# Expert gather in the PEER stage: row-pair landing buffers raised from eight to nine, with the slot, semaphore and SBUF accounting that goes with it

A Trainium2 kernel in raw Bass, reviewed for correctness before it was run.

## The reference

~~~python
import math
import jax, jax.numpy as jnp
from jax import lax
import numpy as np
D_MODEL = 1024
BATCH = 1
SEQ = 128
DEPTH = 2
DEC_BATCH = 1
DEC_SEQ = 512
PAST_LEN = 128
GRID_W = 64
ATT_HEADS = 8
ATT_QK_DIM = 64
ATT_V_DIM = 2 * ATT_QK_DIM
ATT_QK_WIDTH = ATT_HEADS * 2 * ATT_QK_DIM
ATT_WIDTH = ATT_HEADS * ATT_V_DIM
ROPE_BASE = 10000.0
ROPE_AXIS_DIM = ATT_QK_DIM // 2
Q_BLOCK = 128
CONV_WIDTH = D_MODEL
CONV_K = 3
REC_HEADS = 8
REC_DK = 128
REC_DV = D_MODEL // REC_HEADS
REC_KW = REC_HEADS * REC_DK
REC_WIDTH = REC_HEADS * REC_DV
REC_CHUNK = 32
N_BRANCH = 3
PEER_HEADS = 8
PEER_N_KEYS = 128
PEER_N_EXPERTS = PEER_N_KEYS * PEER_N_KEYS
PEER_KEY_DIM = 256
PEER_HALF = PEER_KEY_DIM // 2
PEER_TOPK = 16
PEER_BLOCK = 128
LN_EPS = 1e-5
DEEPNORM_ALPHA = (2 * DEPTH) ** 0.25
DEEPNORM_BETA = (8 * DEPTH) ** -0.25
IN_SIZES = (ATT_QK_WIDTH, ATT_QK_WIDTH, ATT_WIDTH,
            CONV_WIDTH, CONV_WIDTH, CONV_WIDTH,
            REC_KW, REC_KW, REC_KW, REC_WIDTH, REC_WIDTH,
            N_BRANCH * D_MODEL)
W_IN_COLS = sum(IN_SIZES)
kernel_name = 'hybrid_diffusion_trunk_step'
def layer_norm(x, g, b):
    xf = x.astype(jnp.float32)
    mu = jnp.mean(xf, axis=-1, keepdims=True)
    var = jnp.mean(jnp.square(xf - mu), axis=-1, keepdims=True)
    return ((xf - mu) * lax.rsqrt(var + LN_EPS) * g.astype(jnp.float32) + b.astype(jnp.float32)).astype(x.dtype)
def rms_norm(x, g):
    xf = x.astype(jnp.float32)
    y = xf * lax.rsqrt(jnp.mean(jnp.square(xf), axis=-1, keepdims=True) + LN_EPS)
    return (y * g.astype(jnp.float32)).astype(x.dtype)
def split_cols(z):
    outs, start = [], 0
    for n in IN_SIZES:
        outs.append(z[..., start:start + n])
        start += n
    return outs
def rope_axial(x):
    T = x.shape[1]
    n_rows = T // GRID_W
    rows = jnp.repeat(jnp.arange(n_rows), GRID_W)
    cols = jnp.tile(jnp.arange(GRID_W), n_rows)
    freqs = ROPE_BASE ** (-jnp.arange(0, ROPE_AXIS_DIM, 2, dtype=jnp.float32) / ROPE_AXIS_DIM)
    def rot(xa, pos):
        ang = pos.astype(jnp.float32)[:, None] * freqs[None, :]
        cos, sin = jnp.cos(ang)[None, :, None, :], jnp.sin(ang)[None, :, None, :]
        xa = xa.astype(jnp.float32)
        x1, x2 = xa[..., :ROPE_AXIS_DIM // 2], xa[..., ROPE_AXIS_DIM // 2:]
        return jnp.concatenate([x1 * cos - x2 * sin, x1 * sin + x2 * cos], axis=-1)
    out = jnp.concatenate([rot(x[..., :ROPE_AXIS_DIM], rows), rot(x[..., ROPE_AXIS_DIM:], cols)], axis=-1)
    return out.astype(x.dtype)
def diff_attention(q1, q2, k1, k2, v, lam):
    B, T, H, dq = q1.shape
    nb = T // Q_BLOCK
    scale = dq ** -0.5
    def blocks(a):
        return a.reshape(B, nb, Q_BLOCK, H, dq).transpose(1, 0, 2, 3, 4)
    def one(qs):
        a1, a2 = qs
        s1 = jnp.einsum('bqhd,bkhd->bhqk', a1, k1).astype(jnp.float32) * scale
        s2 = jnp.einsum('bqhd,bkhd->bhqk', a2, k2).astype(jnp.float32) * scale
        pmap = jax.nn.softmax(s1, axis=-1) - lam * jax.nn.softmax(s2, axis=-1)
        return jnp.einsum('bhqk,bkhv->bqhv', pmap.astype(v.dtype), v)
    o = lax.map(one, (blocks(q1), blocks(q2)))
    return o.transpose(1, 0, 2, 3, 4).reshape(B, T, H, v.shape[-1])
def short_conv(u, w, b):
    up = jnp.pad(u, ((0, 0), (1, 1), (0, 0)))
    return up[:, :-2] * w[0] + up[:, 1:-1] * w[1] + up[:, 2:] * w[2] + b
def forget_log(fx, lb, shape):
    f = lb + (1.0 - lb) * jax.nn.sigmoid(fx.astype(jnp.float32))
    return jnp.log(f).reshape(shape)
def hgrn2_scan(q, logf, inp, s0):
    B, T, H, DK = q.shape
    DV = inp.shape[-1]
    n = T // REC_CHUNK
    def chunks(a):
        return a.astype(jnp.float32).reshape(B, n, REC_CHUNK, H, a.shape[-1]).transpose(1, 0, 3, 2, 4)
    k = -jnp.expm1(logf)
    mask = jnp.tril(jnp.ones((REC_CHUNK, REC_CHUNK), dtype=bool))
    def step(S, xs):
        qc, lc, kc, ic = xs
        b = jnp.cumsum(lc, axis=2)
        rel = jnp.where(mask[:, :, None], b[:, :, :, None, :] - b[:, :, None, :, :], -jnp.inf)
        A = jnp.einsum('bhtk,bhtsk,bhsk->bhts', qc, jnp.exp(rel), kc)
        o = jnp.einsum('bhts,bhsv->bhtv', A, ic) + jnp.einsum('bhtk,bhkv->bhtv', qc * jnp.exp(b), S)
        bl = b[:, :, -1:, :]
        S = jnp.exp(bl[:, :, 0, :])[..., None] * S + jnp.einsum('bhsk,bhsv->bhkv', kc * jnp.exp(bl - b), ic)
        return S, o
    S, o = lax.scan(step, s0.astype(jnp.float32), (chunks(q), chunks(logf), chunks(k), chunks(inp)))
    o = o.transpose(1, 0, 3, 2, 4).reshape(B, T, H, DV)
    return o, S
def token_mixer(h, l, p, ctx):
    B, T, _ = h.shape
    zq, zk, zv, zb, zc, zx, rq, rff, rfb, ri, rg, zg = split_cols(h @ p['w_in'])
    q = zq.reshape(B, T, ATT_HEADS, 2, ATT_QK_DIM)
    q1, q2 = q[..., 0, :], q[..., 1, :]
    k = zk.reshape(B, T, ATT_HEADS, 2 * ATT_QK_DIM)
    v = zv.reshape(B, T, ATT_HEADS, ATT_V_DIM)
    lam_init = 0.8 - 0.6 * math.exp(-0.3 * l)
    lp = p['attn_lambda'].astype(jnp.float32)
    lam = jnp.exp(jnp.sum(lp[0] * lp[1])) - jnp.exp(jnp.sum(lp[2] * lp[3])) + lam_init
    q_r = jax.nn.silu(rq).reshape(B, T, REC_HEADS, REC_DK)
    i_r = ri.reshape(B, T, REC_HEADS, REC_DV)
    logf_f = forget_log(rff, p['lb'][0], (B, T, REC_HEADS, REC_DK))
    logf_b = forget_log(rfb, p['lb'][1], (B, T, REC_HEADS, REC_DK))
    if ctx is None:
        k1, k2, vals = k[..., :ATT_QK_DIM], k[..., ATT_QK_DIM:], v
        s0 = jnp.zeros((B, 2, REC_HEADS, REC_DK, REC_DV), jnp.float32)
    else:
        k_ctx, v_ctx, s_ctx = ctx
        k_ctx = k_ctx.astype(k.dtype)
        q1, q2 = rope_axial(q1), rope_axial(q2)
        k1 = jnp.concatenate([rope_axial(k[..., :ATT_QK_DIM]), k_ctx[..., :ATT_QK_DIM]], axis=1)
        k2 = jnp.concatenate([rope_axial(k[..., ATT_QK_DIM:]), k_ctx[..., ATT_QK_DIM:]], axis=1)
        vals = jnp.concatenate([v, v_ctx.astype(v.dtype)], axis=1)
        s0 = s_ctx
    o_att = diff_attention(q1, q2, k1, k2, vals, lam)
    o_att = (rms_norm(o_att, p['attn_subln']) * (1.0 - lam_init)).reshape(B, T, ATT_WIDTH).astype(h.dtype)
    o_conv = zb * short_conv(zc * zx, p['conv_w'], p['conv_b'])
    o_f, s_f = hgrn2_scan(q_r, logf_f, i_r, s0[:, 0])
    o_b, s_b = hgrn2_scan(q_r[:, ::-1], logf_b[:, ::-1], i_r[:, ::-1], s0[:, 1])
    g_r = jax.nn.silu(rg.reshape(B, T, REC_HEADS, REC_DV).astype(jnp.float32))
    o_rec = (rms_norm(o_f + o_b[:, ::-1], p['rec_norm']) * g_r).reshape(B, T, REC_WIDTH).astype(h.dtype)
    gates = jax.nn.sigmoid(zg.reshape(B, T, N_BRANCH, D_MODEL))
    wb = p['w_branch']
    merged = (gates[..., 0, :] * (o_att @ wb[0]) + gates[..., 1, :] * (o_conv @ wb[1])
              + gates[..., 2, :] * (o_rec @ wb[2]))
    out = merged @ p['w_out']
    new_ctx = (k, v, jnp.stack([s_f, s_b], axis=1)) if ctx is None else None
    return out, new_ctx
def peer(h, wq, keys, u_tab, v_tab):
    B, T, D = h.shape
    nb = (B * T) // PEER_BLOCK
    def one(xb):
        q = (xb @ wq).reshape(PEER_BLOCK, PEER_HEADS, 2, PEER_HALF)
        s = jnp.einsum('thpd,hpnd->thpn', q, keys).astype(jnp.float32)
        s_top, i_top = lax.top_k(s, PEER_TOPK)
        cand = s_top[:, :, 0, :, None] + s_top[:, :, 1, None, :]
        cand_idx = i_top[:, :, 0, :, None] * PEER_N_KEYS + i_top[:, :, 1, None, :]
        best, pos = lax.top_k(cand.reshape(PEER_BLOCK, PEER_HEADS, PEER_TOPK * PEER_TOPK), PEER_TOPK)
        idx = jnp.take_along_axis(cand_idx.reshape(PEER_BLOCK, PEER_HEADS, PEER_TOPK * PEER_TOPK), pos, axis=-1)
        g = jax.nn.softmax(best, axis=-1)
        ue = jnp.take(u_tab, idx, axis=0)
        ve = jnp.take(v_tab, idx, axis=0)
        act = jax.nn.gelu(jnp.einsum('td,thkd->thk', xb, ue).astype(jnp.float32), approximate=False)
        return jnp.einsum('thk,thkd->td', (g * act).astype(ve.dtype), ve)
    y = lax.map(one, h.reshape(nb, PEER_BLOCK, D))
    return y.reshape(B, T, D)
def trunk_layer(x, mod, l, p, ctx):
    sh_a, sc_a, g_a, sh_f, sc_f, g_f = jnp.split(mod.astype(x.dtype), 6, axis=-1)
    h = x * (1.0 + sc_a) + sh_a
    mix, new_ctx = token_mixer(h, l, p, ctx)
    x = layer_norm(DEEPNORM_ALPHA * x + g_a * mix, p['ln_g'][0], p['ln_b'][0])
    h = x * (1.0 + sc_f) + sh_f
    ff = peer(h, p['peer_wq'], p['peer_keys'], p['peer_u'], p['peer_v'])
    x = layer_norm(DEEPNORM_ALPHA * x + g_f * ff, p['ln_g'][1], p['ln_b'][1])
    return x, new_ctx
def setup_inputs(seed: int = 0) -> dict:
    key = jax.random.key(seed)
    ks = jax.random.split(key, 24)
    def nrm(k, shape, s):
        return jax.random.normal(k, shape, jnp.float32) * s
    d_inv = D_MODEL ** -0.5
    return {
        'x_prompt': nrm(ks[0], (BATCH, SEQ, D_MODEL), 1.0),
        'x_sample': nrm(ks[1], (DEC_BATCH, DEC_SEQ, D_MODEL), 1.0),
        'c': nrm(ks[2], (DEC_BATCH, D_MODEL), 1.0),
        'cache_attn_k': nrm(ks[3], (DEC_BATCH, DEPTH, PAST_LEN, ATT_HEADS, 2 * ATT_QK_DIM), 1.0),
        'cache_attn_v': nrm(ks[4], (DEC_BATCH, DEPTH, PAST_LEN, ATT_HEADS, ATT_V_DIM), 1.0),
        'state_hgrn': nrm(ks[5], (DEC_BATCH, DEPTH, 2, REC_HEADS, REC_DK, REC_DV), 0.3),
        'c_ctx': nrm(ks[6], (D_MODEL,), 1.0),
        'mod_w': nrm(ks[7], (DEPTH, D_MODEL, 6 * D_MODEL), 0.5 * d_inv),
        'mod_b': nrm(ks[8], (DEPTH, 6 * D_MODEL), 0.01),
        'w_in': nrm(ks[9], (DEPTH, D_MODEL, W_IN_COLS), d_inv),
        'attn_lambda': nrm(ks[10], (DEPTH, 4, ATT_QK_DIM), 0.1),
        'attn_subln': 1.0 + nrm(ks[11], (DEPTH, ATT_V_DIM), 0.02),
        'conv_w': nrm(ks[12], (DEPTH, CONV_K, CONV_WIDTH), 0.5),
        'conv_b': nrm(ks[13], (DEPTH, CONV_WIDTH), 0.01),
        'rec_lb': nrm(ks[14], (DEPTH, 2, REC_KW), 1.0),
        'rec_norm': 1.0 + nrm(ks[15], (DEPTH, REC_DV), 0.02),
        'w_branch': nrm(ks[16], (DEPTH, N_BRANCH, D_MODEL, D_MODEL), d_inv),
        'w_out': nrm(ks[17], (DEPTH, D_MODEL, D_MODEL), DEEPNORM_BETA * d_inv),
        'ln_g': 1.0 + nrm(ks[18], (DEPTH, 2, D_MODEL), 0.02),
        'ln_b': nrm(ks[19], (DEPTH, 2, D_MODEL), 0.01),
        'peer_wq': nrm(ks[20], (DEPTH, D_MODEL, PEER_HEADS * PEER_KEY_DIM), d_inv),
        'peer_keys': nrm(ks[21], (DEPTH, PEER_HEADS, 2, PEER_N_KEYS, PEER_HALF), PEER_HALF ** -0.5),
        'peer_u': nrm(ks[22], (DEPTH, PEER_N_EXPERTS, D_MODEL), d_inv),
        'peer_v': nrm(ks[23], (DEPTH, PEER_N_EXPERTS, D_MODEL), DEEPNORM_BETA),
    }
def reference(x_prompt, x_sample, c, cache_attn_k, cache_attn_v, state_hgrn, c_ctx,
              mod_w, mod_b, w_in, attn_lambda, attn_subln, conv_w, conv_b, rec_lb, rec_norm,
              w_branch, w_out, ln_g, ln_b, peer_wq, peer_keys, peer_u, peer_v):
    lb_all = jnp.cumsum(jax.nn.softmax(rec_lb.astype(jnp.float32), axis=0), axis=0)
    lb_all = lb_all - lb_all[:1]
    y_p, y_s = x_prompt, x_sample
    ks, vs, ss = [], [], []
    for l in range(DEPTH):
        p = {'w_in': w_in[l], 'attn_lambda': attn_lambda[l], 'attn_subln': attn_subln[l],
             'conv_w': conv_w[l], 'conv_b': conv_b[l], 'lb': lb_all[l], 'rec_norm': rec_norm[l],
             'w_branch': w_branch[l], 'w_out': w_out[l], 'ln_g': ln_g[l], 'ln_b': ln_b[l],
             'peer_wq': peer_wq[l], 'peer_keys': peer_keys[l], 'peer_u': peer_u[l], 'peer_v': peer_v[l]}
        m_ctx = (jax.nn.silu(c_ctx) @ mod_w[l] + mod_b[l])[None, None, :]
        y_p, (k_l, v_l, s_l) = trunk_layer(y_p, m_ctx, l, p, None)
        ks.append(k_l)
        vs.append(v_l)
        ss.append(s_l)
        m_lat = (jax.nn.silu(c) @ mod_w[l] + mod_b[l])[:, None, :]
        y_s, _ = trunk_layer(y_s, m_lat, l, p, (cache_attn_k[:, l], cache_attn_v[:, l], state_hgrn[:, l]))
    new_cache_attn_k = jnp.stack(ks, axis=1)
    new_cache_attn_v = jnp.stack(vs, axis=1)
    new_state_hgrn = jnp.stack(ss, axis=1)
    return (y_p, y_s, new_cache_attn_k, new_cache_attn_v, new_state_hgrn)
_drawn_inputs = setup_inputs
def setup_inputs(seed=0):
    import zlib
    import numpy as np
    out = dict(_drawn_inputs(seed))
    spreads = {}
    factors = {'cache_attn_k': 4.561,
     'cache_attn_v': 4.187,
     'state_hgrn': 8.0,
     'mod_b': 3.001,
     'attn_lambda': 8.0,
     'attn_subln': 31.162,
     'conv_b': 39.366,
     'rec_norm': 36.265}
    for name, (base, spread) in spreads.items():
        noise = np.random.default_rng([zlib.crc32(name.encode()), seed]).standard_normal(out[name].shape)
        drawn = base * np.exp(spread * noise) if base else spread * noise
        out[name] = __import__('jax').numpy.asarray(drawn.astype(out[name].dtype))
    for name, factor in factors.items():
        out[name] = (out[name] * factor).astype(out[name].dtype)
    return out
~~~

## The kernel before

This version passed the check below.

Parts that the change does not touch are left out, as marked.

~~~python
import itertools
import math
from contextlib import ExitStack, contextmanager
import numpy as np
import concourse.bass as bass
from concourse import mybir
F32 = mybir.dt.float32
F32R = mybir.dt.float32r
U32 = mybir.dt.uint32
ALU = mybir.AluOpType
ACT = mybir.ActivationFunctionType
AX = mybir.AxisListType
P = 128
D = 1024
KT = D // P
DEPTH = 2
LAT = 512
CTX = 128
TOK = LAT + CTX
NB = TOK // P
CHUNK = 512
HALF = CHUNK // 2
HEADS = 8
QK = 64
SCALE = QK ** -0.5
LEVELS = 7
EXPERTS = 128 * 128
PH = 8
TOPK = 16
EPS = 1e-5
ALPHA = (2 * DEPTH) ** 0.25
LOWEST = -3.0e38
TINY = 2.0 ** -63
GRID_W = 64
PAD = TOK + 4
LAM_INIT = [0.8 - 0.6 * math.exp(-0.3 * l) for l in range(DEPTH)]
ZQ, ZK, ZV, ZB, ZC, ZX, RQ, RFF, RFB, RI, RG, ZG = 0, 2, 4, 6, 8, 10, 12, 14, 16, 18, 20, 22
COUNT = itertools.count()
def fresh(name):
    return f"{name}_{next(COUNT)}"
class Steps:
    def __init__(self, eng, sem, base=0):
        self.eng, self.sem, self.base, self.n = eng, sem, base, 0
    def mark(self, ins):
        self.n += 1
        ins.then_inc(self.sem, 1)
        return self.base + self.n
    def __call__(self, ins):
        self.eng.wait_ge(self.sem, self.mark(ins))
@contextmanager
def stage(nc, *names):
    with ExitStack() as ctx:
        sems = [ctx.enter_context(nc.semaphore(fresh(n))) for n in names]
# ... lines 54 to 60 left out
class Job:
    def __init__(self, weights, act_split, channel_major, engine, evac, after_on=None, after=None, after_all=False):
        self.weights, self.act_split, self.channel_major = weights, act_split, channel_major
        self.engine, self.evac, self.after_on, self.after, self.after_all = engine, evac, after_on, after, after_all
# ... lines 65 to 89 left out
def bank_pair(ps):
    return ps[:].rearrange("p (b n) -> p b n", b=2)[:, :, 0:TOK // 2]
def token_pair(row):
    return row.rearrange("p (b n) -> p b n", b=2)
def low_part(nc, low, full, high):
    return nc.vector.tensor_tensor(low, full, high.bitcast(F32), ALU.subtract)
def keep_going(nc, room, ident, n):
    for _ in range(n):
        nc.tensor.transpose(room, ident[:], ident[:])
def projections(nc, name, jobs, ring, ident, beside=None, then=None):
    beside = beside or Beside()
# ... lines 101 to 109 left out
    PIECES = KT
    with ExitStack() as ctx:
        psum = [ctx.enter_context(nc.psum_tensor(fresh(f"{name}_ps{i}"), [P, 1024], F32)) for i in range(4)]
        w_high = [ctx.enter_context(nc.sbuf_tensor(fresh(f"{name}_wh{i}"), [P, KT, HALF], F32R)) for i in range(2)]
        w_low = [ctx.enter_context(nc.sbuf_tensor(fresh(f"{name}_wl{i}"), [P, KT, HALF], F32R)) for i in range(2)]
        with stage(nc, f"{name}_w0", f"{name}_w1", f"{name}_tile", f"{name}_free0", f"{name}_free1",
# ... lines 116 to 136 left out
            def _(sp):
# ... lines 138 to 143 left out
                if then is not None:
# ... lines 145 to 147 left out
                    sp.wait_ge(next_in, 16)
            @block.tensor
            def _(pe):
                keep_going(nc, psum[3][:, 0:P], ident, 8)
                for t, (r, m) in enumerate(tiles):
                    job, ps = runs[r][0], psum[t % 4]
                    if isinstance(job, Turn):
                        pe.wait_ge(slot_free[t % 4], t // 4)
                        pe.wait_ge(beside.ready, m + 1)
                        for k in range(KT):
                            last = nc.tensor.transpose(ps[:, k * P:(k + 1) * P], job.rows[:, m, k * P:(k + 1) * P], job.ident[:])
                        last.then_inc(tile_done, 1)
                        continue
# ... lines 161 to 268 left out
MOD_CHUNKS = 6 * D // CHUNK
MOD_GROUPS = 4
FIRST_CHUNKS = 2 * D // CHUNK
# ... lines 272 to 286 left out
def begin(nc, T, h_split, ident, ring, main, room):
    high, low = h_split
    with ExitStack() as ctx:
        def sb(name, shape, dt=F32):
            return ctx.enter_context(nc.sbuf_tensor(fresh(name), shape, dt))
# ... lines 292 to 300 left out
        ps_mod = ctx.enter_context(nc.psum_tensor(fresh("mod_ps"), [P, FIRST_CHUNKS * P], F32))
        psum = [ctx.enter_context(nc.psum_tensor(fresh(f"mt_ps{i}"), [P, D], F32)) for i in range(2)]
        with stage(nc, *[f"be_w{i}" for i in range(FIRST_CHUNKS)], "be_cond", "be_lb", "be_x", "be_copied", "be_bias", "be_vec", "be_zero", "be_silu",
# ... lines 304 to 337 left out
            def _(pool):
                nc.gpsimd.memset(csilu[:], 0.0).then_inc(zeroed, 1)
            @block.scalar
            def _(act):
# ... lines 342 to 365 left out
            def _(dve):
                V = nc.vector
# ... lines 368 to 421 left out
class ConvBeside(Beside):
# ... lines 423 to 427 left out
    def prepare(self, pool):
        for p0, p1 in ((0, 1), (LAT + 1, LAT + 3), (TOK + 3, TOK + 4)):
            self.nc.gpsimd.memset(self.u[:, :, p0:p1], 0.0).then_inc(self.S[1], 1)
    def wait(self, dve):
        dve.wait_ge(self.S[0], 16)
        dve.wait_ge(self.S[1], 3)
def conv_branch(nc, l, T, h_split, u, y, merged_t, ring, ident):
    with ExitStack() as ctx:
        cw = ctx.enter_context(nc.sbuf_tensor(fresh("conv_w_sb"), [P, KT, 4], F32))
        out_split = [ctx.enter_context(nc.sbuf_tensor(fresh(f"conv_out_{part}"), [P, KT, TOK], F32R)) for part in ("high", "low")]
# ... lines 438 to 474 left out
HALF_TURN = [*range(16, 32), *range(16)]
class RotationBeside(Beside):
    names = ("tables", "lam", "cache", "lamsum")
    def __init__(self, nc, ctx, T, l, o_tok, room):
        def sb(name, shape):
            return ctx.enter_context(nc.sbuf_tensor(fresh(name), shape, F32))
# ... lines 481 to 505 left out
    def rotate(self, step, x, first):
        V = self.nc.vector
# ... lines 508 to 514 left out
def attention(nc, l, T, h_split, o_tok, v_tok, ring, ident):
    with ExitStack() as ctx:
        def sb(name, shape):
            return ctx.enter_context(nc.sbuf_tensor(fresh(name), shape, F32))
# ... lines 519 to 537 left out
def attention_core(nc, l, T, q_t, k_t, v_tok, o_tok, ring, ident, beside):
    BLOCKS, KEYS = NB, LAT + CTX
    UNITS = HEADS * BLOCKS
    with ExitStack() as ctx:
        def sb(name, shape):
            return ctx.enter_context(nc.sbuf_tensor(fresh(name), shape, F32))
# ... lines 544 to 547 left out
        ps_mod = ctx.enter_context(nc.psum_tensor(fresh("att_ps_mod"), [P, 512], F32))
        ps_s = ctx.enter_context(nc.psum_tensor(fresh("att_ps_s"), [P, 2, 1024], F32))
        ps_t = ctx.enter_context(nc.psum_tensor(fresh("att_ps_t"), [P, 1024], F32))
        ps_o = ctx.enter_context(nc.psum_tensor(fresh("att_ps_o"), [P, 512], F32))
        PIECES = MOD_CHUNKS if l + 1 < DEPTH else MOD_CHUNKS - FIRST_CHUNKS
        csilu, pieces = sb("att_csilu", [P, KT, 32]), [sb(f"att_piece{j}", [P, P]) for j in range(2)]
        MOD_UNITS = (2, BLOCKS - 1)
# ... lines 555 to 567 left out
        with stage(nc, "ac_score", "ac_bias",
# ... lines 569 to 670 left out
            def _(dve):
                V = nc.vector
# ... lines 673 to 707 left out
class NormBeside(Beside):
    names = ("column", "ms", "root", "ready")
    def __init__(self, nc, ctx, name, o_tok, scratch, weight, factor):
        def sb(n, shape):
            return ctx.enter_context(nc.sbuf_tensor(fresh(f"{name}_{n}"), shape, F32))
# ... lines 713 to 746 left out
class ScanHead:
    def __init__(self, ctx, nc, d):
        def sb(name, shape, dt=F32):
            return ctx.enter_context(nc.sbuf_tensor(fresh(f"scan{d}_{name}"), shape, dt))
# ... lines 751 to 754 left out
class BoundsBeside(Beside):
# ... lines 756 to 777 left out
    def pool_after_tile(self, pool, step, t):
        if t != self.first_ready:
            return
        pool.wait_ge(step.sem, step.n)
        self.nc.gpsimd.tensor_scalar(self.head.lf[:], self.first, TINY, None, ALU.max).then_inc(self.S[2], 1)
        pool.wait_ge(self.S[2], 1)
        self.nc.gpsimd.tensor_scalar(self.first, self.first, -1.0, 1.0, ALU.mult, ALU.add).then_inc(self.S[5], 1)
    def scalar_after_half(self, act, i):
        if i != self.n_halves - 2:
# ... lines 787 to 795 left out
def recurrent_branch(nc, l, T, h_split, q_t, o_tok, kk, ring, ident):
    with ExitStack() as ctx:
        i_tok = ctx.enter_context(nc.sbuf_tensor(fresh("rec_i"), [P, NB, D], F32))
# ... lines 799 to 806 left out
        for d, first in enumerate((RFF, RFB)):
            with ExitStack() as bounds:
                head = ScanHead(bounds, nc, d)
                loop = bounds.enter_context(ExitStack())
                lb = loop.enter_context(nc.sbuf_tensor(fresh(f"rec_bounds{d}"), [P, 2, D], F32))
# ... lines 812 to 832 left out
def recurrent_out(nc, l, T, h_split, o_tok, sig, merged_t, ring, ident):
    with ExitStack() as ctx:
        branch_split = [ctx.enter_context(nc.sbuf_tensor(fresh(f"rec_out_{part}"), [P, KT, TOK], F32R)) for part in ("high", "low")]
# ... lines 836 to 889 left out
def attention_out(nc, l, T, h_split, o_tok, sig, merged_t, x_tok, norm, rows, ring, ident):
    with ExitStack() as ctx:
        branch_split = [ctx.enter_context(nc.sbuf_tensor(fresh(f"att_out_{part}"), [P, KT, TOK], F32R)) for part in ("high", "low")]
# ... lines 893 to 930 left out
def scan(nc, l, T, d, q_t, i_tok, kk, o_tok, ring, ident, then, head):
    blocks = list(range(NB)) if d == 0 else list(range(NB - 1, -1, -1))
    G = HEADS // 2
    W = G * P
    UNITS, GROUPS = NB * HEADS, NB * HEADS // G
    SUB, COMPS = 32, 6
    CW = COMPS * SUB
    XW = LEVELS + 1
    LAST = LEVELS * P
    PAIRS, GP, BLOCK_PAIRS = UNITS // 2, G // 2, HEADS // 2
    OFF = 512
    CTX_BLOCK = NB - 1
    edge = P - 1 if d == 0 else 0
    upper, lower = (1, 0) if d == 0 else (0, 1)
    with ExitStack() as ctx:
        def sb(name, shape, dt=F32):
            return ctx.enter_context(nc.sbuf_tensor(fresh(f"scan{d}_{name}"), shape, dt))
# ... lines 948 to 959 left out
        ps_d = [ctx.enter_context(nc.psum_tensor(fresh(f"scan{d}_ps_d{j}"), [P, 1024], F32)) for j in range(2)]
        ps_a = ctx.enter_context(nc.psum_tensor(fresh(f"scan{d}_ps_a"), [P, 1024], F32))
        ps_o = [ctx.enter_context(nc.psum_tensor(fresh(f"scan{d}_ps_o{j}"), [P, 512], F32)) for j in range(2)]
# ... lines 963 to 975 left out
        SIDES = 2 * LEVELS
# ... lines 977 to 984 left out
        with stage(nc, "sc_in", "sc_gate", "sc_ln", "sc_high", "sc_low", "sc_span", "sc_exped", "sc_turned", "sc_kdec",
# ... lines 986 to 990 left out
            def _(sp):
                one = bass.ds(l, 1)
                sp.dma_start(state[:], T["state"][one, d].rearrange("a p n -> (a p) n")).then_inc(loaded, 16)
                def new_state():
                    sp.wait_ge(s_done, (blocks.index(CTX_BLOCK) + 1) * BLOCK_PAIRS)
                    sp.dma_start(T["new_state"][one, d].rearrange("a p n -> (a p) n"), state_ctx).then_inc(s_out, 16)
                if blocks[0] == CTX_BLOCK:
# ... lines 998 to 1004 left out
            def _(pe):
# ... lines 1006 to 1092 left out
                keep_going(nc, ps_d[0][:, 0:P], ident, 16)
            @block.gpsimd
            def _(pool):
                def clamp(g):
                    if g >= 2:
                        pool.wait_ge(low_done, g - 1)
                    nc.gpsimd.tensor_scalar(lf[:], group(kk, g), TINY, None, ALU.max).then_inc(gate_ready, 1)
                    pool.wait_ge(gate_ready, g)
                    nc.gpsimd.tensor_scalar(group(kk, g), group(kk, g), -1.0, 1.0, ALU.mult, ALU.add).then_inc(rest_ready, 1)
                def carrying(q):
                    pool.wait_ge(exped, span_item(2 * q + 1) + 1)
                    if q >= 2:
                        pool.wait_ge(o_done, q - 1)
                    b, h = where(2 * q)
                    nc.gpsimd.tensor_tensor(carried[q % 2][:], xs[q % 2][:, :, LAST:], q_t[:, h:h + 2, b * P:(b + 1) * P], ALU.mult).then_inc(carry_ready, 1)
                clamp(1)
                clamp(2)
# ... lines 1110 to 1163 left out
            def _(dve):
                step = Steps(dve, dve_steps)
                V = nc.vector
# ... lines 1167 to 1219 left out
                    if q + 1 < PAIRS:
                        times(q + 1)
                    if q % GP == 0 and g + 1 < GROUPS:
                        decayed(g + 1)
                    if q % GP == 0 and g + 2 < GROUPS:
                        low(g + 2)
                    assemble(q)
                    if q:
                        carry(q - 1)
                carry(PAIRS - 1)
def experts(nc, l, T, h_split, h_tok, y_tok, r_tok, norm, early, small, ident, uv_in, ring, middle, x_to, w_next):
    units = NB * PH
    with ExitStack() as ctx:
        def sb(name, shape, dt=F32):
            return ctx.enter_context(nc.sbuf_tensor(fresh(name), shape, dt))
        SLOTS = DIAGS = 8
        pair_row = [room[:].rearrange("p k n -> p (k n)")[:, s * 2 * D:(s + 1) * 2 * D] for room in (*ring, *early) for s in range(2)]
        u_row, v_row = ([row[:, side * D:(side + 1) * D] for row in pair_row] for side in range(2))
        used = [0, 0]
        def carve(i, *shape):
            size = math.prod(shape)
            piece = small[i][:, used[i]:used[i] + size]
            used[i] += size
            return piece if len(shape) == 1 else piece.rearrange("p (a n) -> p a n", a=shape[0])
        keys, raw = carve(0, 2 * PH, P), carve(0, KT, HALF)
        raw_first = ring[1][:].rearrange("p k n -> p (k n)")[:, 0:KT * HALF].rearrange("p (k n) -> p k n", k=KT)
        n_tok = y_tok
        q_t = [carve(0, 2, 2 * P) for _ in range(2)]
        diag = [carve(1, P) for _ in range(DIAGS)]
        lists, cand = carve(1, 2, P), carve(1, TOPK * TOPK)
        hit = carve(1, 2, TOPK * TOPK).rearrange("p a (i j) -> p a i j", i=TOPK)
        with ExitStack() as asking:
            w_high, w_low = ([asking.enter_context(nc.sbuf_tensor(fresh(f"ex_{n}{j}"), [P, KT, HALF], F32R)) for j in range(2)]
                             for n in ("wh", "wl"))
        first_rows, later_rows, gate, more_rows = (sb(f"ex_rows{j}", [P, 2, D]) for j in range(4))
        index = [sb(f"ex_index{j}", [P, TOPK], U32) for j in range(4)]
        centred = [sb(f"ex_centred{j}", [P, TOPK]) for j in range(4)]
        dot = [sb(f"ex_dot{j}", [P, TOPK]) for j in range(2)]
        act_v = [sb(f"ex_act{j}", [P, TOPK]) for j in range(2)]
        soft = [sb(f"ex_soft{j}", [P, TOPK]) for j in range(2)]
        total = [sb(f"ex_total{j}", [P, 1]) for j in range(2)]
        share = [sb(f"ex_share{j}", [P, TOPK]) for j in range(2)]
        wgt = [sb(f"ex_w{j}", [P, TOPK]) for j in range(2)]
# ... lines 1263 to 1275 left out
        FIRST = (PH - 1) * NB
        ps_y = [ctx.enter_context(nc.psum_tensor(fresh(f"ex_ps_y{j}"), [P, D], F32)) for j in range(2)]
        ps_ask = ctx.enter_context(nc.psum_tensor(fresh("ex_ps_q"), [P, D], F32))
        ps_q, ps_s = ps_ask[:, 0:4 * P].rearrange("p (a n) -> p a n", a=2), ps_ask[:, 4 * P:6 * P]
        ps_h = ctx.enter_context(nc.psum_tensor(fresh("ex_ps_h"), [P, D], F32))
        LEAD = 3
# ... lines 1282 to 1286 left out
        with stage(nc, "ex_in", "ex_wraw", "ex_high", "ex_low", "ex_asked", "ex_turned", "ex_scored", "ex_udone", "ex_vdone", "ex_gelu",
# ... lines 1288 to 1291 left out
            (loaded, raw_in, high_done, low_done, asked, turned, scored, dotted, v_used, gelu_done,
             weighed, diag_ready, y_out, going, dve_steps, routed, recip_done, share_ready, soft_done, centred_done, picking, listed, rows_ready,
             x_in, gate_in, gb_in, vec_in, tail_steps, var_done, root_done, x_done, h_done, transposed, new_high, new_low, stored,
             head_root, head_steps, n_done, n_scaled, h_turned, h_high, h_low, kept, first_gb) = sems
            head_psum = ps_y
            new_psum = [ps_ask] * (NB - 1) + [ps_h]
            JOBS = 3 * PH
            @block.sync
            def _(sp):
# ... lines 1301 to 1305 left out
                sp.wait_ge(n_done, 2)
                sp.dma_start(keys, T["peer_keys"][bass.ds(l, 1)].rearrange("a p s n -> (a p) s n")).then_inc(loaded, 16)
                for b in range(NB):
                    sp.wait_ge(n_done, b + 1)
# ... lines 1310 to 1313 left out
                sp.wait_ge(asked, JOBS - 3)
                for j, row in enumerate(("ln_g", "ln_b")):
                    sp.dma_start(first_rows[:, j, :], T[row][bass.ds(l, 1), 0, :].to_broadcast([P, D])).then_inc(first_gb, 16)
                for cond in range(2):
                    sp.dma_start(gate[:, cond, :], mod_row(T, l, cond, 5)).then_inc(gate_in, 16)
# ... lines 1319 to 1329 left out
                if goes_on:
                    for cond in range(2):
                        for j in range(2):
                            sp.dma_start(vec[cond][:, j, :], mod_row(T, l + 1, cond, j)).then_inc(vec_in, 16)
                sp.wait_ge(scored, units)
                for j, row in enumerate(("ln_g", "ln_b")):
                    sp.dma_start(gb[:, j, :], T[row][bass.ds(l, 1), 1, :].to_broadcast([P, D])).then_inc(gb_in, 16)
                for b in range(2, NB):
                    residual_in(b)
                for b in range(3):
                    x_out(b)
                if goes_on:
                    sp.wait_ge(v_used, TOPK * units - SLOTS + 2)
                    sp.dma_start(ring[0][:], w_next).then_inc(stored, 16)
                for b in range(3, NB):
                    x_out(b)
                sp.wait_ge(stored, 16 * (NB + goes_on))
            @block.gpsimd
            def _(pool):
                for n in range(units):
                    pool.wait_ge(routed, n + 1)
                    for s in range(TOPK):
                        if TOPK * n + s >= SLOTS:
                            pool.wait_ge(v_used, TOPK * n + s + 1 - SLOTS)
                        pool.sem_inc(going, 1)
                        nc.gpsimd.indirect_dma_start(pair_row[s % SLOTS], None, T["peer_uv"], bass.IndirectOffsetOnAxis(
                            ap=index[n % 4][:, s:s + 1], axis=0)).then_inc(uv_in[s % SLOTS], 16)
                nc.gpsimd.drain()
            @block.vector
            def _(dve):
                V = nc.vector
                def choose(n, part):
                    def chosen(step, ins):
                        ins.then_inc(dve_steps, 1)
                        assert step <= CHOICE_STEPS
                    def behind(step):
                        dve.wait_ge(dve_steps, n * CHOICE_STEPS + step)
                    full = [P, 2, TOPK, TOPK]
                    lo = 0 if part < 4 else 8
                    if part == 0:
                        dve.wait_ge(scored, n + 1)
                        V.tensor_copy(lists[:], ps_s[:, 0:2 * P].rearrange("p (a n) -> p a n", a=2)).then_inc(listed, 1)
# ... lines 1372 to 1434 left out
                    if part == 15:
                        behind(14)
                        chosen(15, V.scalar_tensor_tensor(num[:, 0], num[:, 0], float(P), num[:, 1], ALU.mult, ALU.add))
                        behind(15)
                        V.tensor_scalar(index[n % 4][:], num[:, 0], base[:, bass.ds(l, 1)], None, ALU.add).then_inc(routed, 1)
                def shares(n):
                    dve.wait_ge(soft_done, n + 1)
                    if n >= 2:
                        dve.wait_ge(weighed, TOPK * (n - 1))
                    V.reciprocal(total[n % 2][:], total[n % 2][:]).then_inc(recip_done, 1)
                    dve.wait_ge(recip_done, n + 1)
                    V.tensor_scalar(share[n % 2][:], soft[n % 2][:], total[n % 2][:], None, ALU.mult).then_inc(share_ready, 1)
                def low(h):
                    dve.wait_ge(high_done, h + 1)
# ... lines 1449 to 1461 left out
                def gather_sum(n):
# ... lines 1463 to 1466 left out
                    if h == 0:
                        V.tensor_copy(y_tok[:, b, :], ps_y[n % 2][:]).then_inc(y_out, 1)
                    else:
                        V.tensor_tensor(y_tok[:, b, :], y_tok[:, b, :], ps_y[n % 2][:], ALU.add).then_inc(y_out, 1)
                tail = Steps(dve, tail_steps)
                def again_times(b):
# ... lines 1473 to 1520 left out
                def behind_dot(n, s):
# ... lines 1522 to 1526 left out
                    if FIRST < n < FIRST + 3:
# ... lines 1528 to 1540 left out
                        if s == 15:
                            again_plus(b + 1)
                    if n == units - 2:
                        if s == 0:
                            one_plus()
# ... lines 1546 to 1575 left out
                        if s == 15:
                            again_plus(3)
                    if n == units - 1:
                        if s == 0:
                            new_low_of(1)
# ... lines 1581 to 1619 left out
                centre(3)
                centre(4)
                for b in range(2, NB):
                    scaled(b)
                dve.wait_ge(loaded, 48)
                for part in range(TOPK):
                    choose(0, part)
                head_low_of(2)
                head_low_of(3)
                for part in range(TOPK):
                    choose(1, part)
                for n in range(units):
                    h, b = where(n)
                    dve.wait_ge(rows_ready, n + 1)
                    for s in range(TOPK):
                        row = u_row[s % SLOTS]
                        dve.wait_ge(uv_in[s % SLOTS], (l * units + n) * 32 + 16 * (s // SLOTS + 1))
                        V.tensor_tensor_reduce(out=row, in0=row, in1=ps_h[:], scale=1.0, scalar=0.0, op0=ALU.mult,
                                               op1=ALU.add, accum_out=dot[n % 2][:, s:s + 1]).then_inc(dotted, 1)
                        if n == 0 and s == 1:
                            head_low_of(4)
                            shares(0)
                        if n + 2 < units:
                            if s == 1:
                                choose(n + 2, 0)
                            if s:
                                choose(n + 2, s)
                        if s == 7 and n + 1 < units:
                            shares(n + 1)
                        if n == 0 and s == 9:
                            low(1)
                        if s == 11 and b == NB - 1 and h + 2 < PH:
# ... lines 1652 to 1656 left out
                again_plus(4)
                gather_sum(units - 1)
                gated(4)
                residual(4)
# ... lines 1661 to 1670 left out
            def _(act):
# ... lines 1672 to 1691 left out
                def soften(n):
                    act.wait_ge(centred_done, n + 1)
                    if n >= 2:
                        act.wait_ge(share_ready, n - 1)
                    act.activation(soft[n % 2][:], centred[n % 4][:], ACT.Exp, accum_out=total[n % 2][:]).then_inc(soft_done, 1)
                def head_high_of(b):
                    act.wait_ge(h_turned, b + 1)
# ... lines 1699 to 1719 left out
                soften(0)
                for n in range(units):
                    h, b = where(n)
                    if n + 1 < units:
                        soften(n + 1)
                    if n == units - 2:
                        roots(2, 0, 2)
                    if n == units - 1:
                        roots(3, 2, 3)
                    for s in range(TOPK):
                        r, at = TOPK * n + s, slice(s, s + 1)
                        act.wait_ge(dotted, r + 1)
                        if s == TOPK - 1 and n + 1 < units:
                            rows_of(n + 1)
                        act.activation(act_v[n % 2][:, at], dot[n % 2][:, at], ACT.Gelu).then_inc(gelu_done, 1)
# ... lines 1735 to 1738 left out
                        act.wait_ge(weighed, r + 1)
                        if r >= DIAGS:
                            act.wait_ge(v_used, r + 1 - DIAGS)
                        act.activation(diag[s % DIAGS], ident[:], ACT.Copy, scale=wgt[n % 2][:, at]).then_inc(diag_ready, 1)
                        if s == 9 and n and n + LEAD < units and where(n + LEAD)[1] % 2 == 0:
                            turn(n + LEAD)
                        if s == 10 and b == 2 and h + 2 < PH:
                            high(h + 2)
                        if n == units - 2 and s == 8:
                            new_high_of(0)
                        if n == units - 2 and s == 14:
                            new_high_of(1)
                        if n == units - 1 and s == 9:
                            new_high_of(2)
                            roots(4, 3, 4)
                new_high_of(3)
                roots(5, 4, 5)
                new_high_of(4)
            @block.tensor
            def _(pe):
                def ask(n, sides=(0, 1)):
# ... lines 1760 to 1765 left out
                    for a in sides:
                        w_cols, toks = slice(a * P, (a + 1) * P), slice(b * P, b * P + width)
                        for k in range(KT):
                            for m, (w, x) in enumerate(((w_high, 0), (w_high, 1), (w_low, 0))):
                                last = nc.tensor.matmul(ps_q[:, a, 0:width], w[h % 2][:, k, w_cols], h_split[x][:, k, toks],
                                                        start=k == 0 and m == 0, stop=k == KT - 1 and m == 2)
                    if 1 in sides:
                        last.then_inc(asked, 1)
                def score(n):
                    h, b = where(n)
                    job = query_job(n)
                    pe.wait_ge(turned, job + 1)
                    if n:
                        pe.wait_ge(listed, n)
                    toks = slice(b % 2 * P, (b % 2 + 1) * P) if b < NB - 1 else slice(0, P)
                    for a in range(2):
                        last = nc.tensor.matmul(ps_s[:, a * P:(a + 1) * P], q_t[job % 2][:, a, toks], keys[:, 2 * h + a, :], start=True, stop=True)
                    last.then_inc(scored, 1)
                def sums(n, s):
                    pe.wait_ge(uv_in[s % SLOTS], (l * units + n) * 32 + 16 * (s // SLOTS + 1))
                    pe.wait_ge(diag_ready, TOPK * n + s + 1)
                    for c in (0, 512):
                        last = nc.tensor.matmul(ps_y[n % 2][:, c:c + 512], diag[s % DIAGS], v_row[s % SLOTS][:, c:c + 512], start=s == 0, stop=s == TOPK - 1)
                    last.then_inc(v_used, 1)
                def head_turn(b):
                    pe.wait_ge(n_scaled, b + 1)
                    if b >= 2:
                        pe.wait_ge(h_low, b - 1)
                    for k in range(KT):
                        last = nc.tensor.transpose(head_psum[b % 2][:, k * P:(k + 1) * P], h_tok[:, b, k * P:(k + 1) * P], ident[:])
                    last.then_inc(h_turned, 1)
                def new_turn(b):
                    if not goes_on:
                        return
                    pe.wait_ge(h_done, b + 1)
                    if b == 0:
                        pe.wait_ge(turned, JOBS)
                        pe.wait_ge(listed, units)
                    elif b < NB - 1:
                        pe.wait_ge(new_low, b)
                    else:
                        pe.wait_ge(dotted, TOPK * units)
                    for k in range(KT):
                        last = nc.tensor.transpose(new_psum[b][:, k * P:(k + 1) * P], h_new[:, b, k * P:(k + 1) * P], ident[:])
                    last.then_inc(transposed, 1)
                keep_going(nc, ps_y[1][:, 0:P], ident, 32)
                head_turn(0)
                head_turn(1)
# ... lines 1814 to 1825 left out
                pe.wait_ge(h_low, 5)
                for n in range(units):
                    if n >= 2:
                        pe.wait_ge(y_out, n - 1)
                    for s in range(TOPK):
                        if s in (2, 5) and n and n + LEAD < units and where(n + LEAD)[1] % 2 == 0:
                            ask(n + LEAD, (0,) if s == 2 else (1,))
                        if s == TOPK - 3 and n + LEAD < units:
                            score(n + LEAD)
                        sums(n, s)
                        if n == units - 2 and s == 6:
                            new_turn(0)
                        if n == units - 2 and s == 12:
                            new_turn(1)
                        if n == units - 1 and s == 7:
                            new_turn(2)
                new_turn(3)
                if goes_on:
                    pe.wait_ge(y_out, units - 1)
                    keep_going(nc, ps_y[0][:, 0:P], ident, 40)
                new_turn(4)
                if goes_on:
                    keep_going(nc, ps_y[0][:, 0:P], ident, 24)
CHOICE_STEPS = 15
def token_rows(x_rows):
    return lambda b: x_rows[b * P:(b + 1) * P, :]
def trunk(nc, T, depth=DEPTH, stop=None):
    with ExitStack() as ctx:
        def sb(name, shape, dt=F32):
            return ctx.enter_context(nc.sbuf_tensor(fresh(name), shape, dt))
        ident = sb("ident", [P, P])
        main = sb("main", [P, KT, TOK])
        rooms = [sb(f"room{i}", [P, KT, PAD]) for i in range(2)]
        h_split = [sb(f"h_{part}", [P, KT, TOK], F32R) for part in ("high", "low")]
        ring = [sb(f"ring{i}", [P, KT, CHUNK]) for i in range(2)]
        norm = sb("norm_stats", [P, NB, 12]), sb("norm_mv", [P, NB, 2])
        def flat(t):
            return t[:].rearrange("p k t -> p (k t)")[:, 0:KT * TOK]
        def by_token(t):
            return flat(t).rearrange("p (b n) -> p b n", b=NB)
        def by_channel(t):
            return flat(t).rearrange("p (k t) -> p k t", k=KT)
        y_tok = by_token(main)
        uv_in = [ctx.enter_context(nc.semaphore(fresh(f"uv_in{s}"))) for s in range(TOPK // 2)]
        middle = token_rows(T["x_rows"])
        def rows(b):
            return T["y_sample"][b * P:(b + 1) * P, :] if b < NB - 1 else T["y_prompt"]
        begin(nc, T, h_split, ident, ring, main, rooms)
        for l in range(depth):
            recurrent_branch(nc, l, T, h_split, main, by_token(rooms[0]), by_token(rooms[1]), ring, ident)
            recurrent_out(nc, l, T, h_split, by_token(rooms[0]), by_channel(rooms[1]), main, ring, ident)
            conv_branch(nc, l, T, h_split, rooms[0], rooms[1], main, ring, ident)
            attention(nc, l, T, h_split, by_token(rooms[0]), by_token(rooms[1]), ring, ident)
            attention_out(nc, l, T, h_split, by_token(rooms[0]), by_channel(rooms[1]), main, by_token(rooms[1]), norm, rows, ring, ident)
            with ExitStack() as peer:
                early = [peer.enter_context(nc.sbuf_tensor(fresh(f"early{i}"), [P, KT, CHUNK], F32)) for i in range(2)]
                small = peer.enter_context(nc.sbuf_tensor(fresh("peer_small"), [P, 2 * D], F32))
                experts(nc, l, T, h_split, by_token(rooms[0]), y_tok, by_token(rooms[1]), norm, early, (flat(rooms[1]), small), ident, uv_in, ring, middle, rows,
                        T["w_first"][bass.ds(l + 1, 1)].rearrange("a p k n -> (a p) k n") if l + 1 < depth else None)
def constants():
    eye = np.eye(P, dtype=np.float32)
# ... lines 1887 to 1908 left out
    for c in range(P):
        axis, place = (c % QK) // half, c % half
        ang = (tok // GRID_W if axis == 0 else tok % GRID_W).astype(np.float32) * freqs[place % quarter]
        cos[c], sin[c] = np.cos(ang), np.sin(ang)
        if place < quarter:
# ... lines 1914 to 1921 left out
def layouts(a):
# ... lines 1923 to 1930 left out
    mod_b = mod_b.reshape(DEPTH, MOD_CHUNKS, P, P)
    conv = np.concatenate([a["conv_w"], a["conv_b"][:, None, :]], axis=1)
    return {
        "x_sample": a["x_sample"].reshape(LAT, D), "x_prompt": a["x_prompt"].reshape(CTX, D),
# ... lines 1935 to 1941 left out
        "peer_keys": a["peer_keys"].reshape(DEPTH, 2 * PH, P, P).transpose(0, 3, 1, 2),
        "peer_uv": np.concatenate([a["peer_u"], a["peer_v"]], axis=-1).reshape(DEPTH * EXPERTS, 2 * D),
    }
OUTPUTS = {"y_prompt": (CTX, D), "y_sample": (LAT, D), "new_k": (DEPTH, CTX, D), "new_v": (DEPTH, CTX, D),
           "new_state": (DEPTH, 2, P, D)}
SCRATCH = {"x_rows": (TOK, D), "mod_rows": (DEPTH + 1, 2, 6 * D), "mod_silu": (P, KT, 32), "lb_rows": (2, DEPTH, 2, D)}
def build(nc, arrays, depth=DEPTH, stop=None):
    tensors = {n: nc.dram_tensor(f"in_{n}", a.shape, F32, kind="ExternalInput").ap() for n, a in arrays.items()}
    tensors.update({n: nc.dram_tensor(f"out_{n}", s, F32, kind="ExternalOutput").ap() for n, s in OUTPUTS.items()})
    tensors.update({n: nc.dram_tensor(n, s, F32, kind="Internal").ap() for n, s in SCRATCH.items()})
    trunk(nc, tensors, depth, stop)
def kernel(**inputs):
    import concourse.bacc as bacc
    from concourse.bass_utils import run_bass_kernel_spmd
    arrays = layouts({k: np.asarray(v) for k, v in inputs.items()})
    arrays.update(constants())
    arrays = {k: np.ascontiguousarray(v) for k, v in arrays.items()}
    nc = bacc.Bacc("TRN2", target_bir_lowering=False, num_devices=1)
    build(nc, arrays)
    got = run_bass_kernel_spmd(nc, [{f"in_{k}": a for k, a in arrays.items()}], core_ids=[0]).results[0]
    out = {n: got[f"out_{n}"] for n in OUTPUTS}
    state = out["new_state"].reshape(DEPTH, 2, P, HEADS, P).transpose(0, 1, 3, 2, 4)
    return (out["y_prompt"].reshape(1, CTX, D), out["y_sample"].reshape(1, LAT, D),
            out["new_k"].reshape(1, DEPTH, CTX, HEADS, P), out["new_v"].reshape(1, DEPTH, CTX, HEADS, P),
            np.ascontiguousarray(state)[None])
~~~

## The change

The expert stage gathers one pair of u and v rows per routed expert. It now keeps nine such gathers in flight instead of eight, so that more of the DMA latency hides behind the dot products and weighted sums. Nine does not divide the sixteen picks of a unit, so slots and landing counts come from the running request number through `slot(n, s)` and `landing(n, s)`. The ninth 8 KiB row pair is paid for by halving the DMA descriptor scratch, and it is placed first in `pair_row` so that `ring[0]` still comes free early enough to prefetch the next layer's weights.

~~~diff
--- before.py
+++ after.py
@@ -31,8 +31,9 @@
 ALPHA = (2 * DEPTH) ** 0.25
 LOWEST = -3.0e38
 TINY = 2.0 ** -63
 GRID_W = 64
+SLOTS = 9
 PAD = TOK + 4
 LAM_INIT = [0.8 - 0.6 * math.exp(-0.3 * l) for l in range(DEPTH)]
 ZQ, ZK, ZV, ZB, ZC, ZX, RQ, RFF, RFB, RI, RG, ZG = 0, 2, 4, 6, 8, 10, 12, 14, 16, 18, 20, 22
 COUNT = itertools.count()
@@ -1231,10 +1232,17 @@
     units = NB * PH
     with ExitStack() as ctx:
         def sb(name, shape, dt=F32):
             return ctx.enter_context(nc.sbuf_tensor(fresh(name), shape, dt))
-        SLOTS = DIAGS = 8
-        pair_row = [room[:].rearrange("p k n -> p (k n)")[:, s * 2 * D:(s + 1) * 2 * D] for room in (*ring, *early) for s in range(2)]
+        DIAGS = 8
+        ninth = sb("ex_ninth", [P, 2 * D])
+        pair_row = [ninth[:], *(room[:].rearrange("p k n -> p (k n)")[:, s * 2 * D:(s + 1) * 2 * D] for room in (*ring, *early) for s in range(2))]
+        def landing(n, s):
+            r, total = TOPK * n + s, TOPK * units
+            here = (total - r % SLOTS + SLOTS - 1) // SLOTS
+            return uv_in[r % SLOTS], 16 * (l * here + r // SLOTS + 1)
+        def slot(n, s):
+            return (TOPK * n + s) % SLOTS
         u_row, v_row = ([row[:, side * D:(side + 1) * D] for row in pair_row] for side in range(2))
         used = [0, 0]
         def carve(i, *shape):
             size = math.prod(shape)
@@ -1351,10 +1359,10 @@
                     for s in range(TOPK):
                         if TOPK * n + s >= SLOTS:
                             pool.wait_ge(v_used, TOPK * n + s + 1 - SLOTS)
                         pool.sem_inc(going, 1)
-                        nc.gpsimd.indirect_dma_start(pair_row[s % SLOTS], None, T["peer_uv"], bass.IndirectOffsetOnAxis(
-                            ap=index[n % 4][:, s:s + 1], axis=0)).then_inc(uv_in[s % SLOTS], 16)
+                        nc.gpsimd.indirect_dma_start(pair_row[slot(n, s)], None, T["peer_uv"], bass.IndirectOffsetOnAxis(
+                            ap=index[n % 4][:, s:s + 1], axis=0)).then_inc(landing(n, s)[0], 16)
                 nc.gpsimd.drain()
             @block.vector
             def _(dve):
                 V = nc.vector
@@ -1631,10 +1639,10 @@
                 for n in range(units):
                     h, b = where(n)
                     dve.wait_ge(rows_ready, n + 1)
                     for s in range(TOPK):
-                        row = u_row[s % SLOTS]
-                        dve.wait_ge(uv_in[s % SLOTS], (l * units + n) * 32 + 16 * (s // SLOTS + 1))
+                        row = u_row[slot(n, s)]
+                        dve.wait_ge(*landing(n, s))
                         V.tensor_tensor_reduce(out=row, in0=row, in1=ps_h[:], scale=1.0, scalar=0.0, op0=ALU.mult,
                                                op1=ALU.add, accum_out=dot[n % 2][:, s:s + 1]).then_inc(dotted, 1)
                         if n == 0 and s == 1:
                             head_low_of(4)
@@ -1781,12 +1789,12 @@
                     for a in range(2):
                         last = nc.tensor.matmul(ps_s[:, a * P:(a + 1) * P], q_t[job % 2][:, a, toks], keys[:, 2 * h + a, :], start=True, stop=True)
                     last.then_inc(scored, 1)
                 def sums(n, s):
-                    pe.wait_ge(uv_in[s % SLOTS], (l * units + n) * 32 + 16 * (s // SLOTS + 1))
+                    pe.wait_ge(*landing(n, s))
                     pe.wait_ge(diag_ready, TOPK * n + s + 1)
                     for c in (0, 512):
-                        last = nc.tensor.matmul(ps_y[n % 2][:, c:c + 512], diag[s % DIAGS], v_row[s % SLOTS][:, c:c + 512], start=s == 0, stop=s == TOPK - 1)
+                        last = nc.tensor.matmul(ps_y[n % 2][:, c:c + 512], diag[s % DIAGS], v_row[slot(n, s)][:, c:c + 512], start=s == 0, stop=s == TOPK - 1)
                     last.then_inc(v_used, 1)
                 def head_turn(b):
                     pe.wait_ge(n_scaled, b + 1)
                     if b >= 2:
@@ -1865,9 +1873,9 @@
             return flat(t).rearrange("p (b n) -> p b n", b=NB)
         def by_channel(t):
             return flat(t).rearrange("p (k t) -> p k t", k=KT)
         y_tok = by_token(main)
-        uv_in = [ctx.enter_context(nc.semaphore(fresh(f"uv_in{s}"))) for s in range(TOPK // 2)]
+        uv_in = [ctx.enter_context(nc.semaphore(fresh(f"uv_in{s}"))) for s in range(SLOTS)]
         middle = token_rows(T["x_rows"])
         def rows(b):
             return T["y_sample"][b * P:(b + 1) * P, :] if b < NB - 1 else T["y_prompt"]
         begin(nc, T, h_split, ident, ring, main, rooms)
@@ -1955,9 +1963,9 @@
     from concourse.bass_utils import run_bass_kernel_spmd
     arrays = layouts({k: np.asarray(v) for k, v in inputs.items()})
     arrays.update(constants())
     arrays = {k: np.ascontiguousarray(v) for k, v in arrays.items()}
-    nc = bacc.Bacc("TRN2", target_bir_lowering=False, num_devices=1)
+    nc = bacc.Bacc("TRN2", target_bir_lowering=False, num_devices=1, dynamic_dma_scratch_size=8192)
     build(nc, arrays)
     got = run_bass_kernel_spmd(nc, [{f"in_{k}": a for k, a in arrays.items()}], core_ids=[0]).results[0]
     out = {n: got[f"out_{n}"] for n in OUTPUTS}
     state = out["new_state"].reshape(DEPTH, 2, P, HEADS, P).transpose(0, 1, 3, 2, 4)
~~~

## The check

The check is the build for the chip, then a run in the instruction-level simulator with its race detector on. The run must end, and the outputs must be finite and agree with the reference within bounds. The ways it can end:

A. it passes
B. a data race: two accesses to the same memory (SBUF, PSUM or DRAM) that nothing orders, a PSUM bank conflict among them
C. a semaphore race: a wait that different increments can meet, or an increment or clear that is not ordered with a wait and can change what the wait sees
D. deadlock or hang: instructions wait on each other for ever, whether the build finds the cycle, the simulator stops, or the run times out
E. NaN or inf turns up in an output or on the way
F. wrong values: finite, but they differ from the reference by more than the check allows
G. a read of memory that was never written or still holds another tile's data, or an access out of bounds
H. the build refuses the kernel: no space, an operand or instruction that the hardware rules do not allow, or a check of the builder such as low-precision accumulation
I. the chip stops the program with an error

## The review, before the run

**Landing counts.** `units` is 40, so `total` is 640, and 640 = 71·9 + 1. `here = (total - r % SLOTS + SLOTS - 1) // SLOTS` gives 648 // 9 = 72 for slot 0. It gives 647 // 9 = 71 for slot 1 and 640 // 9 = 71 for slot 8. That is 72 + 8·71 = 640, which is right.

In layer 0 the last wait on slot 0 is 16·72 = 1152 (r = 639). Layer 1 starts slot 0 at 16·(72 + 1) and the other slots at 16·(71 + 1). `uv_in` lives in `trunk` across both layers, so the base `l * here` is needed and correct per slot. The largest value is 2304, below the old maximum of 2560.

All three users changed together. Pool increments `landing(n, s)[0]` and writes `pair_row[slot(n, s)]`. DVE and PE both use `wait_ge(*landing(n, s))` with `u_row[slot(n, s)]` and `v_row[slot(n, s)]`.

**Reuse of a slot.** Gather r waits `v_used >= r + 1 - 9`, meaning request r − 9 is finished on PE. The in-place DVE product on the u half is ordered through `dotted`, the gelu, `weighed`, `diag_ready` and then PE. Each slot semaphore therefore has one DMA in flight, and no wait can be met by another gather's partial increments.

**Prefetch into `ring[0]`.** This is the likeliest place for a slip, since it kept its old text: `sp.wait_ge(v_used, TOPK * units - SLOTS + 2)` is now 633, so requests 0 to 632 are finished. With `ninth` first, `ring[0]` holds slots 1 and 2. Their last requests are 631 and 632 (631 mod 9 = 1, 632 mod 9 = 2). Request 639 falls on slot 0, which is `ninth`. The wait is exact.

**Start of the stage.** `raw_first` is the first 2048 floats of `ring[1]`, formerly slot 2 and now slot 3. All first gathers sit behind `routed >= 1`, as before. That point needs head 0's scores, and so the staged weights already used.

**`diag` and `index`.** `DIAGS` stays 8, which divides 16, so `diag[s % DIAGS]` with `v_used >= r + 1 - DIAGS` still holds. `index[(n + 2) % 4]` is rewritten by `choose(n + 2, 15)`, after DVE has waited for every landing of unit n − 2.

**SBUF.** `ninth` takes 2·1024·4 = 8192 bytes per partition. The shown tensors alive in the stage come to about 211,100 bytes before the change, against about 212,800. Afterwards it is about 219,300 against about 221,000, which is the same margin. `ninth` is allocated before the `asking` stack, so the four `ex_rows` tensors still lie exactly over `w_high` and `w_low`, whose handover waits are unchanged.

**Descriptor scratch.** `dynamic_dma_scratch_size=8192` deserves the least trust. The Trainium skill's page "DMA: Bandwidth & Descriptors" gives 16-byte descriptors in rings that live in this SBUF carveout. A gather moves 128 rows, about 8 data descriptors per engine per side plus one for completion. Nine in flight need about 81 per ring, while 8192 bytes of a partition hold 512. The remaining doubt is whether the builder accepts the argument and returns the space.

**Reads of unwritten memory.** Each gather fills all 128 partitions and all 2·D columns of `ninth` before DVE or PE reads it.

**Names and deadlock.** `total` inside `landing` is local and does not disturb the `total` tiles. The global `SLOTS` serves the retained Pool and SP lines. A deeper ring only loosens Pool's waits, so no new cycle appears. One extra semaphore counts against the 256 on the core, of which some are reserved.

**Numerics.** The same operations run in the same order, and only addresses differ. Lines not shown could hold an assumption that slots follow `s % 8`, but every visible use was converted.

Chances: A 88%, B 3%, C 2%, D 1%, E 0.5%, F 1%, G 0.5%, H 3.5%, I 0.5%.

Forecast: A

## The result

The version passed the check. It also gave the right result on a Trainium2 chip.

## Which parts matter

Each of these was run through the same check:

- the change without its part at lines 1355 to 1356 (from `nc.gpsimd.indirect_dma_start(pair_row[s % SLOTS], None, T["peer_uv"], `) of the kernel before: failed with a data race ("RaceCondition: Single-core race (core 0) / WRITE(ex_ninth_384) without proper synchronization with prior op READ(ex_ninth_384) which is PE instruction #11917, but this WRITE is only synchronized with PE instructions through #11914. The current op is SDMA packets on SWDGE queue 0 (qPoolDynamic) engines 0,1,2,3,4,5,6,7,8,9,10,11,12,13,14,15 (#16 on engine 0). / Prior Instruction I-30151 :  PE Matmult wait:S[ex_diagd_439]>=10 out=[dt.float32@ex_ps_y0_424_set:[[1024, 128], [1, 512]]] in=[dt.float32@ex_ninth_384_set+1024:[[2048, 128], [1, 512]], dt.float32@pe")
- the change without its part at lines 1635 to 1636 (from `row = u_row[s % SLOTS]`) of the kernel before: deadlocked ("DeadlockException: Deadlock detected! / simulate(): machine quiescent with 19 timeline(s) still parked — deadlock: /   core 0 I-17932: parked on SemWait { wait: SyncWait { sync_type: semaphore, id: 159, ant_name: Some("ex_low_431"), wait_mode: sem_ge_imm, wait_value: Some(4), wait_reg: None }, receive_overhead_ns: 0 }")
- the change without its part at lines 1785 to 1788 (from `pe.wait_ge(uv_in[s % SLOTS], (l * units + n) * 32 + 16 * (s // SLOTS +`) of the kernel before: deadlocked ("DeadlockException: Deadlock detected! / simulate(): machine quiescent with 10 timeline(s) still parked — deadlock: /   core 0 I-17932: parked on SemWait { wait: SyncWait { sync_type: semaphore, id: 159, ant_name: Some("ex_low_431"), wait_mode: sem_ge_imm, wait_value: Some(4), wait_reg: None }, receive_overhead_ns: 0 }")

## Why

**One request number drives both slot and count.** With nine slots and sixteen picks, a slot's position shifts from unit to unit. `slot(n, s)` and `landing(n, s)` both start from r = TOPK·n + s. Pool, DVE and PE therefore name the same buffer, semaphore and landing for each request. The three left-out runs each put `s % SLOTS` back on one engine, with `SLOTS` now 9. In unit 0 of layer 0 the two forms agree, so the trouble starts no earlier than unit 1.

**Pool, the reuse of a landing buffer.** The wait `pool.wait_ge(v_used, TOPK * n + s + 1 - SLOTS)` frees the buffer of request r − 9. With the old index, request 16 (n = 1, s = 0) goes to slot 0 and waits only for `v_used` 8, so requests 0 to 7 are done. Slot 0 was last filled by request 9.

The tool reports exactly that reader: a Matmult on `ex_ninth_384` that waits `S[ex_diagd_439]>=10`, which is request 9. The new text sends request 16 to slot 7, last used by request 7.

**DVE and PE, the landing counts.** In layer 0 the old wait at (n, s) asks for landing 2n + 1, or 2n + 2 when s ≥ 9. In a nine-slot rotation that is request 18n + s. The engine itself stands at 16n + s, so the demand runs 2n requests ahead.

- Take DVE at n = 5, s = 0, if nothing stops it sooner. It waits for `uv_in[0]` at 176, the eleventh landing in slot 0, which is request 90.
- In Pool's order, request 89 comes before 90 and needs `v_used` 81.
- PE has raised `v_used` at most 80 times. The 81st rise is at the end of `sums(5, 0)`. That follows `diag_ready` 81, which needs `dotted` 81, and that increment stands on the DVE instruction after the parked wait.
- With the old lines on PE, the parked wait is inside `sums(5, 0)` itself, ahead of the increment Pool needs.

Both runs deadlocked. The printed line, a wait on `ex_low_431` for 4, is one of 19 and one of 10 parked timelines, and its code is left out. The cycle above is counted from the code, not read from the message. Hidden delays between a dot and its diagonal could make the DVE stall earlier.

**Carrying the count between layers.** 640 requests give slot 0 72 landings and the other slots 71. `16 * (l * here + r // SLOTS + 1)` uses each slot's own number. A common 71 would let layer 1's first wait on slot 0 (1152) pass on layer 0's last landing. A common 72 would make the other slots wait for a landing that cannot be issued yet. Neither was run.

**The prefetch into `ring[0]`.** `sp.wait_ge(v_used, TOPK * units - SLOTS + 2)` is now 633. Because `ninth` stands first in `pair_row`, `ring[0]` is slots 1 and 2, last used by requests 631 and 632. Had `ninth` been put last, `ring[0]` would hold slot 0, used by request 639, and the same wait would be too early. This was not run.

**Space.** `ninth` needs 8192 bytes per partition, and `dynamic_dma_scratch_size=8192` is meant to give that much back. The build accepted the version. Whether it would refuse the buffer with the old scratch size was not run. Nothing shown measures whether nine gathers in flight are faster than eight.

## On a chip

The chip run gave the right result; one thing it leaves open is how much room half the descriptor scratch leaves under other timing or with more gathers in flight. The Trainium skill's page "Debugging Trainium Hangs" lists too many descriptors for the scratch area on the Pool queue as a cause of hangs; nothing shown says whether the simulator models that limit.

## The review in hindsight

The forecast was right. Two steps decided it: working out 72 landings for slot 0 and 71 for the rest, and placing the last requests 631, 632 and 639 in their slots to test the unchanged `ring[0]` wait. "All three users changed together" was also the right thing to check, since each of the three runs with one user left behind failed.

There is one thin place. The review closed deadlock with "A deeper ring only loosens Pool's waits, so no new cycle appears." That looks at Pool alone. The two deadlocked runs, by the count above, fit a cycle that comes from the consumers' landing counts: a DVE or PE wait that runs ahead of its own request holds back the `v_used` that Pool needs. The review's count check covers this, but its deadlock line does not say so.

Its estimate of about 81 descriptors against 512 per ring rests on a model of the ring layout, and on an indirect gather needing as many descriptors as a plain copy, that nothing shown confirms in full.

## What to carry to other kernels

When the depth of a ring stops dividing the inner loop, take the slot, the semaphore and the landing count from one running request number, and check that every engine using the ring was converted. Start at the first trip on which the old and new formulas differ and follow the gap as it grows: a producer left behind can overwrite a buffer still being read, while a consumer left behind looks at another request's buffer and can come to wait, some trips later, for a landing that its own progress must release. Where semaphores persist across layers, count each slot's landings per layer, and recompute by hand any unchanged wait that contains the depth.
